# A change to a kernel

A Trainium2 kernel in raw Bass. Each change is traced through the code before it is run; then its result is given, and at the end why.

## The inputs

From the reference program:

~~~python
D_MODEL = 1024
BATCH = 1
SEQ = 512
DEPTH = 1
DEC_BATCH = 8
DEC_SEQ = 4
PAST_LEN = 256
PAGE_SIZE = 128
HEAD_DIM = 64
NSA_HEADS = D_MODEL // 128
NSA_KV_HEADS = 2
DSA_HEADS = D_MODEL // 128
DSA_KV_HEADS = 2
N_NSA_KV = 6
CMP_BLOCK = 32
CMP_STRIDE = 16
CMP_HIDDEN = 2 * HEAD_DIM
SEL_BLOCK = 64
N_SEL = 16
WINDOW = 512
IDX_HEADS = 4
IDX_DIM = 64
DSA_TOPK_MAX = 256
ROPE_THETA = 10000.0
Q_BLOCK = 128
EPS = 1e-6
NEG = -1e30
FORCED_SCORE = 1e4
IN_WIDTHS = (
    NSA_HEADS * HEAD_DIM,
    N_NSA_KV * NSA_KV_HEADS * HEAD_DIM,
    NSA_HEADS * 3,
    NSA_HEADS * HEAD_DIM,
    DSA_HEADS * HEAD_DIM,
    2 * DSA_KV_HEADS * HEAD_DIM,
    IDX_HEADS * IDX_DIM,
    IDX_DIM,
    IDX_HEADS,
    DSA_HEADS * HEAD_DIM,
    2 * D_MODEL,
)
IN_TOTAL = sum(IN_WIDTHS)
kernel_name = 'nsa_dsa_gated_hybrid_step'
_drawn_inputs = setup_inputs
def setup_inputs(seed: int = 0) -> dict:
    key = jax.random.key(seed)
    ks = jax.random.split(key, 20)
    f32 = jnp.float32
    n_pages = PAST_LEN // PAGE_SIZE
    n_used = DEC_BATCH * n_pages
    n_pool = n_used + (n_used + 3) // 4
    wb = min(WINDOW, PAST_LEN)
    width = NSA_HEADS * HEAD_DIM
    def nrm(k, shape, s=1.0):
        return jax.random.normal(k, shape, f32) * s
    page_table = jax.random.permutation(ks[0], n_pool)[:n_used].reshape(DEC_BATCH, n_pages).astype(jnp.int32)
    return {
        'x_prompt': nrm(ks[1], (BATCH, SEQ, D_MODEL)),
        'x_sample': nrm(ks[2], (DEC_BATCH, DEC_SEQ, D_MODEL)),
        'cache_nsa_kv': nrm(ks[3], (DEPTH, n_pool, PAGE_SIZE, 4, NSA_KV_HEADS, HEAD_DIM)),
        'cache_dsa_kv': nrm(ks[4], (DEPTH, n_pool, PAGE_SIZE, 2, DSA_KV_HEADS, HEAD_DIM)),
        'cache_dsa_idx_k': nrm(ks[5], (DEPTH, n_pool, PAGE_SIZE, IDX_DIM)),
        'state_nsa_win_kv': nrm(ks[6], (DEPTH, DEC_BATCH, wb, 2, NSA_KV_HEADS, HEAD_DIM)),
        'page_table': page_table,
        'c_prompt': nrm(ks[7], (BATCH, D_MODEL)),
        'c_sample': nrm(ks[8], (DEC_BATCH, D_MODEL)),
        'norm_g': 1.0 + nrm(ks[9], (DEPTH, D_MODEL), 0.02),
        'w_ada': nrm(ks[10], (DEPTH, D_MODEL, 3 * D_MODEL), 0.5 * D_MODEL ** -0.5),
        'b_ada': nrm(ks[11], (DEPTH, 3 * D_MODEL), 0.01),
        'w_in': nrm(ks[12], (DEPTH, D_MODEL, IN_TOTAL), D_MODEL ** -0.5),
        'cmp_pe': nrm(ks[13], (DEPTH, 2, CMP_BLOCK, HEAD_DIM), 0.1),
        'cmp_w1': nrm(ks[14], (DEPTH, 2, CMP_BLOCK * HEAD_DIM, CMP_HIDDEN), (CMP_BLOCK * HEAD_DIM) ** -0.5),
        'cmp_w2': nrm(ks[15], (DEPTH, 2, CMP_HIDDEN, HEAD_DIM), CMP_HIDDEN ** -0.5),
        'w_up_nsa': nrm(ks[16], (DEPTH, width, D_MODEL), width ** -0.5),
        'w_up_dsa': nrm(ks[17], (DEPTH, DSA_HEADS * HEAD_DIM, D_MODEL), (DSA_HEADS * HEAD_DIM) ** -0.5),
        'w_out': nrm(ks[18], (DEPTH, D_MODEL, D_MODEL), D_MODEL ** -0.5),
        'final_g': 1.0 + nrm(ks[19], (D_MODEL,), 0.02),
    }
def setup_inputs(seed=0):
    import zlib
    import numpy as np
    out = dict(_drawn_inputs(seed))
    spreads = {}
    factors = {'cache_nsa_kv': 4.409,
     'cache_dsa_kv': 2.688,
     'cache_dsa_idx_k': 3.016,
     'norm_g': 2.921,
     'b_ada': 4.218,
     'cmp_pe': 8.0,
     'cmp_w1': 3.86,
     'cmp_w2': 3.099,
     'final_g': 2.84}
    for name, (base, spread) in spreads.items():
        noise = np.random.default_rng([zlib.crc32(name.encode()), seed]).standard_normal(out[name].shape)
        drawn = base * np.exp(spread * noise) if base else spread * noise
        out[name] = jnp.asarray(drawn.astype(out[name].dtype))
    for name, factor in factors.items():
        out[name] = (out[name] * factor).astype(out[name].dtype)
    return out
~~~

## The kernel

This version passes the check below. Parts that the changes do not touch are left out, as marked.

~~~python
import math
from contextlib import ExitStack
import concourse.bass as bass
from concourse import mybir
F32 = mybir.dt.float32
F32R = mybir.dt.float32r
I32 = mybir.dt.int32
ALU = mybir.AluOpType
ACT = mybir.ActivationFunctionType
AX = mybir.AxisListType
P = 128
D = 1024
KT = D // P
SEQ = 512
NSEQ, NEW = 8, 4
NS = NSEQ * NEW
TOK = SEQ + NS
# ... lines 18 to 20 left out
NT = 5
HD = 64
# ... lines 23 to 41 left out
STG = [0, 1, 0, 1, 2, 0]
# ... lines 43 to 45 left out
PLAIN, ROT, DSAQ = range(3)
# ... lines 47 to 64 left out
    for kind, n, e in (("mod", (4, 0), "a"), ("qi", 0, "a"), ("modT", (4, 0), "v"), ("qi", 1, "v"), ("ki", 0, "a"),
                       ("si", 0, "v")):
        add(1, kind, n, e)
    for kind, n, e in (("cmpT", 0, "v"), ("cmpT", 1, "a"), ("k", SLC, "a"), ("kn", SLC, "v"), ("ikT", 0, "a"),
                       ("ikT", 1, "v")):
# ... lines 70 to 82 left out
    for kind, n, e in (("qs", ROT, "v"), ("hid", 0, "a"), ("mod", (4, 1), "a"), ("ck", 0, "v"), ("modT", (4, 1), "v")):
# ... lines 84 to 88 left out
    for kind, n, e in (("qs", DSAQ, "v"), ("hid", 1, "a"), ("mod", (5, 0), "a"), ("cvp", 0, "v"), ("cvs", 0, "a"),
                       ("modT", (5, 0), "v")):
        add(4, kind, n, e)
    for kind, n, e in (("mod", (5, 1), "a"), ("selx", 0, "a"), ("selx", 1, "a"), ("modT", (5, 1), "v"),
                       ("grow", 0, "v"), ("grow", 1, "v"), ("k", WIN, "a"), ("kn", WIN, "v")):
# ... lines 94 to 130 left out
LAST_OF = {owner(u): i for i, u in enumerate(UNITS) if REAL[i]}
FIRST_OF = {w: min(i for i, u in enumerate(UNITS) if REAL[i] and owner(u) == w) for w in LAST_OF}
SAMPLE_OWNERS = [w for w in range(len(OWNERS)) if OWNERS[w][0] in "ND"]
# ... lines 134 to 147 stand in the diff
        LOADS.extend([("w", job, 0), *extra, ("w", job, 1)])
    LOADS.append(("w", 6, 0))
    LOADS.extend(("kv", b, T) for b, T in KV_ORDER)
    LOADS.append(("w", 6, 1))
    for job in range(7, len(JOBS)):
        weights(job)
_plan_loads()
TILES = (4, 0, 1, 2, 3)
# ... lines 156 to 168 stand in the diff
        return 2 + LOADS[i][2]
# ... lines 170 to 176 stand in the diff
        return 0 if LOADS[i][2] else THIRD_SLOT
    return i % SLOTS
def before_in_slot(i):
    return max((k for k in range(i) if slot(k) == slot(i)), default=None)
LOAD_AT = {key: i for i, key in enumerate(LOADS)}
# ... lines 182 to 188 left out
TAB = {}
def _table_columns():
    at = 0
# ... lines 192 to 197 left out
NTAB = _table_columns()
TAB_A = TAB["mrow"][0]
def tables():
# ... lines 201 to 219 left out
    s4, g, j, tt = p // 32, p % 32 // 16, p % 16 // 4, p % 4
    ks, kt = np.arange(NS) // NEW, np.arange(NS) % NEW
# ... lines 222 to 244 left out
def spread(ap, at, n):
    dims = [list(d) for d in ap.ap]
    return bass.AP(ap.tensor, ap.offset, dims[:at] + [[0, n]] + dims[at:])
def build(nc, a, o):
    ctx = ExitStack()
    with ctx:
        def sb(name, shape, dt=F32, st=ctx):
            return st.enter_context(nc.sbuf_tensor(name, shape, dt))
        def sem(name):
            return ctx.enter_context(nc.semaphore(name))
        tab = sb("tab", [P, NTAB])
        def tb(name, rows=P):
            return tab[0:rows, TAB[name][0]:TAB[name][1]]
        ident = tb("ident")
        hT = [sb(f"hT_{n}", [P, KT, TOK], F32R) for n in ("hi", "lo")]
        stage = [sb(f"stage{i}", [P, 2048]) for i in range(SLOTS)]
        whl = [[sb(f"w_{n}{i}", [P, 2, 512], F32R) for i in range(2)] for n in ("hi", "lo")]
        cT = sb("cT", [P, KT, 32])
        gateT = sb("gateT", [P, KT, 9])
        mS = sb("b_ada_merged_samples", [P, KT, 2 * NS])
        bada = mS[0:24, 0:2, :].rearrange("p k n -> p (k n)")
        mS = mS[:, :, 0:NS]
        gates = sb("gates", [P, NT, 24])
# ... lines 268 to 274 stand in the diff
        top8 = sb("top8", [P, 8])
        abc = ExitStack()
# ... lines 277 to 299 left out
        w2 = sb("cmp_w2", [P, 2, HD], F32, ab)
# ... lines 301 to 304 left out
        AB = sb("mod_AB", [P, 2, KT, 9], F32, ab)
        hS = sb("h_samples", [P, KT, NS], F32, ab)
# ... lines 307 to 320 left out
        oz = [sb(f"oz_{n}", [P, 8, TOK], F32R, oz_only) for n in ("hi", "lo")]
# ... lines 322 to 330 left out
        mT = [sb(f"mT_{n}", [P, KT, TOK], F32R, d) for n in ("hi", "lo")]
# ... lines 332 to 335 left out
        sumsT = [sb(f"h_sums_{n}", [P, 3, 4, 272], F32R, seven_only) for n in ("hi", "lo")]
# ... lines 337 to 341 left out
        xs = stg[:, :, :].rearrange("p a n -> p (a n)")[:, 0:NT * D].rearrange("p (t n) -> p t n", t=NT)
        mod = stg[:, 2, 0:2048]
# ... lines 344 to 352 left out
        iqz = qT[DSAQ][:, 0, :]
        iqa = qT[DSAQ][0:HD, 2, 0:P]
        gateS = sg2[:, :, :].rearrange("p a n -> p (a n)")[:, 0:2 * P]
        gate_p = zs[:, :, :].rearrange("p a n -> p (a n)")[:, 0:D].rearrange("p (k n) -> p k n", k=KT)
        mod_part = relu_d[:, 0, :]
        psum = ctx.enter_context(nc.psum_tensor("psum", [P, 8, 512], F32))
        bank = [psum[:, i, :] for i in range(8)]
        in_tab, in_tab2, in_c, in_small, in_w2, in_cached = sem("in_tab"), sem("in_tab2"), sem("in_c"), sem("in_small"), sem("in_w2"), sem("in_cached")
# ... lines 361 to 367 stand in the diff
        act_step, dve_step, pool_step = sem("act_step"), sem("dve_step"), sem("pool_step")
        zeroed = sem("zeroed")
        csilu, c_turned, cT_made = sem("csilu"), sem("c_turned"), sem("cT_made")
        small_made = sem("small_made")
# ... lines 372 to 378 stand in the diff
        aux_done, aux_act, aux_dve = sem("aux_done"), sem("aux_act"), sem("aux_dve")
        score_added = sem("score_added")
        sdots_weighted, sel_made = sem("sdots_weighted"), sem("sel_made")
        stored = {n: sem(f"stored_{n}") for n in ("idx", "kv", "dkv", "win", "old", "y")}
        s_done, masked, exped = sem("scores_done"), sem("masked"), sem("exped")
        r_made, scaled = sem("r_made"), sem("scaled")
        pt_done, pt_copied = sem("pt_done"), sem("pt_copied")
        pv_done, o_copied = sem("pv_done"), sem("o_copied")
        oS_laid, oS_turned = sem("oS_laid"), sem("oS_turned")
# ... lines 388 to 398 left out
        def arrived(eng, key):
            i = LOAD_AT[key]
            eng.wait_ge(loaded[slot(i)], 16 * sum(dmas_of(LOADS[k]) for k in range(i + 1) if slot(k) == slot(i)))
        def staged(key):
            if key[:2] == ("w", LAST):
                return w_last[:, key[2], :]
            return ring[slot(LOAD_AT[key])]
# ... lines 406 to 434 left out
        for kind, _ in G_JOBS:
            tiles = NT if kind == "y" else 4
# ... lines 437 to 469 left out
        def piece(n):
            job = max(j for j in range(len(JOBS)) if FIRST[j] <= n)
            q = n - FIRST[job]
            w = T_JOBS[JOBS[job][1]][1] if JOBS[job][0] == "T" else 512
            if job in BY_SEVEN:
                return ("w", job, OPERANDS[q][0]), OPERANDS[q][1], w
            return ("w", job, q // 2), q % 2, w
# ... lines 477 to 500 left out
        def split_views(n, which):
            key, half, w = piece(n)
            kind = JOBS[key[1]][0]
            dst, hi = w_part(which, n, w), w_part(0, n, w)
            if key[1] in BY_SEVEN:
                return [(dst, weights(*key[1:], half), hi)]
            if kind == "T" or kind == "y":
                return [(dst, staged(key)[:, 2 * w * half:2 * w * half + 2 * w], hi)]
            m = {"z": 64, "un": 256, "ud": 256}.get(kind, P)
            src = staged(key)[:, :].rearrange("p (k n) -> p k n", n=2 * m)[:, :, half * m:half * m + m]
            return [(dst.rearrange("p (k n) -> p k n", n=m), src, hi.rearrange("p (k n) -> p k n", n=m))]
        def blocks_of(job):
            return 2 if JOBS[job][0] in ("un", "ud") else 1
        def h_part(x, k):
            return x[:, k, 0:SEQ] if k < KT else x[:, :, SEQ:TOK]
        def h_flat(i, k):
            return (rope_b, relu_d)[i // 2 % 2][:, i % 2, :] if k < KT else hS[:, :, :]
# ... lines 518 to 574 left out
        block = ctx.enter_context(nc.Block())
        @block.sync
        def _(sp):
            sp.dma_start(c_raw[0:1, :], a["c_prompt"]).then_inc(in_c, 16)
            sp.dma_start(c_raw[1:9, :], a["c_sample"]).then_inc(in_c, 16)
            sp.dma_start(tab[:, 0:TAB_A], a["tables"][:, 0:TAB_A]).then_inc(in_tab, 16)
            sp.dma_start(ng8, a["norm_g"].rearrange("l (k p) -> (l k) p", p=P)).then_inc(in_small, 16)
            sp.dma_start(pe32, a["cmp_pe"][0].rearrange("s (i r) d -> (s i) (r d)", r=2)).then_inc(in_small, 16)
            sp.dma_start(bada, a["b_ada"].rearrange("l (r p) -> (l r) p", p=P)).then_inc(in_small, 16)
            sp.dma_start(pages[:, :], a["page_table"].rearrange("s n -> (s n)").rearrange("(a n) -> a n", a=1)).then_inc(in_pages, 16)
            page_of = {}
            def page(i):
                return sp.value_load(pages[0:1, i:i + 1], min_val=0, max_val=a["cache_nsa_kv"].shape[1] - 1)
# ... lines 588 to 594 stand in the diff
                    pg = bass.ds(page(n), 1)
                    if step == 0:
                        at = 4 * (n // 4) + 2 * (n % 2) + n // 2 % 2
                        sp.dma_start(cached[:, HD * at:HD * at + HD],
# ... lines 599 to 605 left out
            for i, key in enumerate(LOADS):
# ... lines 607 to 614 left out
                elif former is not None:
                    old = LOADS[former]
                    if old[0] == "w":
                        sp.wait_ge(lo_made, FIRST[old[1]] + pieces_of_load(*old[1:]))
                        if old[1] in SAMPLED:
                            sp.wait_ge(q_done, 2 * SAMPLED.index(old[1]) + old[2] + 1)
                    elif old[0] == "kv":
                        sp.wait_ge(pv_done, ORD[UNITS.index(("S", *old[1:]))] + 1)
                    elif old[0] == "cmpw":
# ... lines 624 to 633 stand in the diff
                    if job in ("un", "ud"):
                        w = a["w_up_nsa" if job == "un" else "w_up_dsa"][0]
                        for g in range(2):
                            sp.dma_start(st[64 * g:64 * g + 64, :].rearrange("p (j n) -> p j n", j=4),
                                         w[256 * g:256 * g + 256, 512 * c:512 * c + 512]
                                         .rearrange("(j d) n -> d j n", j=4)).then_inc(loaded[s], 16)
# ... lines 640 to 648 left out
                    if job == "z":
                        v = st[:, :].rearrange("p (k g n) -> p k g n", k=KT, g=2)
                        for g in range(2):
                            lo = at + 256 * g + P * e
                            sp.dma_start(v[:, :, g, :], w[:, lo:lo + P].rearrange("(k p) n -> p k n", p=P))\
                                .then_inc(loaded[s], 16)
                    elif job in ("mn", "md"):
                        sp.dma_start(st[:, :].rearrange("p (k n) -> p k n", k=KT),
                                     w[:, at + 256 * e:at + 256 * e + 256].rearrange("(k p) n -> p k n", p=P))\
                            .then_inc(loaded[s], 16)
                    else:
# ... lines 660 to 665 stand in the diff
                                 .rearrange("(k p) n -> p k n", p=P)).then_inc(loaded[s], 16)
                elif kind == "cmpw":
                    sp.dma_start(st[:, :].rearrange("p (i n) -> p i n", i=16),
                                 a["cmp_w1"][0][x].rearrange("(i p) n -> p i n", p=P)).then_inc(loaded[s], 16)
                else:
                    v = st[:, :].rearrange("p (n c) -> p n c", n=8)
                    if x == WIN:
                        sp.dma_start(v, a["state_nsa_win_kv"][0, 4 * e:4 * e + 4]
                                     .rearrange("s (h p) x g d -> p (s h) (x g d)", p=PAGE)).then_inc(loaded[s], 16)
# ... lines 675 to 679 left out
            for t in TILES:
                dst = o["y_s"].rearrange("s t n -> (s t) n") if t == 4 else o["y_p"][0, P * t:P * t + P]
# ... lines 682 to 690 left out
        def _(pool):
# ... lines 692 to 695 left out
            pool.memset(rT[:, :, R_PE[1]:R_ALL], 0.0).then_inc(zeroed, 1)
# ... lines 697 to 701 left out
                    .then_inc(stored[name], 16)
                pool.dma_start(sample, stg[0:NS, buf, 4 * 512 + m[0]:4 * 512 + m[1]]).then_inc(stored[name], 16)
# ... lines 704 to 720 stand in the diff
                                   a["state_nsa_win_kv"][0, :, NEW:PAST].rearrange("s w x g d -> s (w x g d)"))\
                        .then_inc(stored["old"], 16)
                for n in before_evac(job):
                    if n < POOL_SPLITS:
                        split_lo(n)
                c0, H = ROPED[job]
                for t in TILES:
                    r = rows(t)
                    n = NT * job + place(t)
                    dst = stg[0:r, STG[job], 512 * t + c0:512 * t + c0 + HD * H]
                    rb = rope_b[0:r, n % 2, 0:HD * H]
                    if t == 4 and job in BY_QUARTERS:
                        dst, rb = stg_quarters(STG[job]), rope_b[:, n % 2, 0:P]
# ... lines 734 to 785 left out
        def _(pe):
            mm = pe.matmul
# ... lines 788 to 793 left out
            for k in range(KT):
                last = pe.transpose(bank[5][:, 9 * k:9 * k + 9], rb_all[0:9, P * k:P * k + P], ident[0:9, 0:9])
            last.then_inc(c_turned, 1)
            pe.wait_ge(in_small, 48)
# ... lines 798 to 872 stand in the diff
                    left = mS
                    pe.wait_ge(mT_lo, 4 * e + 4)
# ... lines 875 to 952 left out
            def by_seven(job):
# ... lines 954 to 956 left out
                def product(q, out, moving, first, last):
                    left = [w_part(x, n + q, 512).rearrange("p (k n) -> p k n", k=4) for x in range(2)]
                    for k in range(4):
# ... lines 960 to 963 left out
                        for tile in range(2):
                            for x, m in ((0, 0), (1, 0), (0, 1)):
                                done = mm(out[:, tile, :], left[x][:, k, P * tile:P * tile + P], moving[m][:, k, :],
                                          start=(first and k + x + m == 0), stop=(last and k == 3 and m == 1),
                                          skip_group_check=True)
# ... lines 969 to 991 left out
            def feature_major(job):
# ... lines 993 to 995 left out
                tiles = KT // each
                for n in range(FIRST[job] + (job == G0), FIRST[job + 1]):
# ... lines 998 to 1001 left out
                    for x in range(each):
# ... lines 1003 to 1015 left out
                        for k in range(tiles):
                            mov = [y[:, k + (4 if kind == "ud" else 0), :] for y in (oz if each == 2 else hT)]
                            for w, m in ((0, 0), (1, 0), (0, 1)):
                                for h in range(2):
                                    last = mm(out[:, h, :], left[w][:, k, P * x:P * x + P], halves(mov[m])[:, h, :],
                                              start=(k == 0 and w + m == 0), stop=(k == tiles - 1 and m == 1),
                                              skip_group_check=True)
# ... lines 1023 to 1031 left out
            def aux(slot):
                for i, (at, kind, n, _) in enumerate(AUX):
                    if at != slot:
                        continue
                    out = bank[5 + i % 3]
                    if i >= 3:
# ... lines 1038 to 1044 stand in the diff
                            last = mm(out[:, 16 * k:16 * k + 9], mod_part[:, P * k:P * k + P], tb("gsel"),
                                      start=True, stop=True)
                    elif kind == "qi":
# ... lines 1048 to 1137 left out
                    elif kind == "selx":
                        pe.wait_ge(sel_made, 1)
                        last = mm(out[:, 0:NKS], tb("expand", NS)[:, P * n:P * n + P], scoreS[:, :], start=True,
                                  stop=True)
                    elif kind == "grow":
                        pe.wait_ge(t_act, act_tiles(J_WIN, 3))
# ... lines 1144 to 1157 stand in the diff
            def banks_free(u):
                read = 0
# ... lines 1160 to 1170 left out
            def scores(u):
# ... lines 1172 to 1184 left out
                elif kind == "P":
                    parts = pieces_of(unit)
                    for k, (br, t, c0) in enumerate(parts):
                        left = qT[ROT if br < DSA else DSAQ][:, unit[2], P * t:P * t + P]
                        n = P * (t + 1)
                        for g in range(2):
                            half = slice(64 * g, 64 * g + 64)
# ... lines 1192 to 1329 left out
        def _(act):
            A = act.activation
            told = {}
            latest = []
            def tell(s):
                told[id(s)] = told.get(id(s), 0) + 1
                latest[:] = [s, told[id(s)]]
                return s, 1
            def own():
                if latest:
                    act.wait_ge(*latest)
            def link(ins):
                ins.then_inc(*tell(act_step))
                own()
# ... lines 1344 to 1348 left out
            for t in range(NT):
# ... lines 1350 to 1352 left out
                A(rTs[0:rows(t), 0:4, :], xs[0:rows(t), t, :].rearrange("p (a n) -> p a n", a=4), ACT.Square,
                  accum_out=norm[0:rows(t), t:t + 1])\
                    .then_inc(*tell(squared))
            act.wait_ge(ms_made, 2)
# ... lines 1357 to 1368 stand in the diff
                    act.wait_ge(sum_made, 4 * BY_SEVEN.index(job) + OPERANDS[n - FIRST[job]][2])
                if n - FIRST[job] < 2:
                    act.wait_ge(piece_used, n - 1)
                else:
                    act.wait_ge(half_used, by_seven_before(n - 1))
                A(half_of(dst, 0), half_of(src, 0), ACT.Copy).then_inc(*tell(hi_half))
                own()
                act.wait_ge(piece_used, n - 1)
                A(half_of(dst, 1), half_of(src, 1), ACT.Copy).then_inc(*tell(hi_made))
            def split_hi(n):
                own()
                arrived(act, piece(n)[0])
                job = piece(n)[0][1]
                if job in BY_SEVEN:
                    halves_hi(job, n)
                    return
                if n >= FIRST[LAST]:
                    act.wait_ge(piece_used, FIRST[LAST - 1])
                elif n >= 2:
                    act.wait_ge(piece_used, n - 1)
# ... lines 1389 to 1416 stand in the diff
                    for h in range(4):
                        last = A(iwr[NS * h:NS * h + NS, :], bank[4][NS * h:NS * h + NS, P + h:P + h + 1], ACT.Copy)
                elif job == J_KV:
                    for q in (0, 1, 3):
                        A(st[:, P * q:P * q + P], quarter[q], ACT.Copy)
# ... lines 1422 to 1430 left out
            def read_tiles(job):
                if not ACT_READS[job]:
                    return
                if job == J_KV:
# ... lines 1435 to 1441 stand in the diff
                    act.wait_ge(aux_done, aux_last_read(J_NQ))
                for t in TILES:
# ... lines 1444 to 1447 left out
                    st = stg[0:r, STG[job], 512 * t:512 * t + 512]
# ... lines 1449 to 1616 left out
            for job in range(G0, len(JOBS)):
# ... lines 1618 to 1653 left out
                if kind == "y":
                    for n in before_evac(job):
                        split_hi(n)
                    for i, t in enumerate(TILES):
# ... lines 1658 to 1662 left out
                        if c:
                            own()
                            act.wait_ge(y_ms, i + 1)
                            A(norm[0:r, 18 + t:19 + t], norm[0:r, 2 * t + 1:2 * t + 2], ACT.Sqrt, scale=1.0 / D,
                              bias=norm[0:r, 12 + t:13 + t]).then_inc(*tell(y_root))
# ... lines 1668 to 1674 left out
        def _(dve):
            told = {}
            latest = []
            def tell(s):
                told[id(s)] = told.get(id(s), 0) + 1
                latest[:] = [s, told[id(s)]]
                return s, 1
            def own():
                if latest:
                    dve.wait_ge(*latest)
            def link(ins):
                ins.then_inc(*tell(dve_step))
                own()
            tt, ts, stt, cp = dve.tensor_tensor, dve.tensor_scalar, dve.scalar_tensor_tensor, dve.tensor_copy
            dve.wait_ge(c_turned, 1)
# ... lines 1690 to 1702 stand in the diff
            dve.wait_ge(rooted, 1)
            link(dve.reciprocal(norm[:, 24:28], norm[:, 16:20]))
            link(dve.reciprocal(norm[0:NS, 28:29], norm[0:NS, 20:21]))
            for t in range(NT):
# ... lines 1707 to 1767 stand in the diff
                if piece(n)[0][1] in BY_SEVEN:
                    (dst, src, hi), = split_views(n, 1)
                    arrived(dve, piece(n)[0])
                    dve.wait_ge(hi_half, by_seven_before(n + 1))
                    tt(half_of(dst, 0), half_of(src, 0), half_of(hi, 0).bitcast(F32), ALU.subtract)\
                        .then_inc(*tell(lo_half))
                    own()
                    dve.wait_ge(hi_made, n + 1)
                    tt(half_of(dst, 1), half_of(src, 1), half_of(hi, 1).bitcast(F32), ALU.subtract)\
                        .then_inc(*tell(lo_made))
                    return
                dve.wait_ge(hi_made, n + 1)
                arrived(dve, piece(n)[0])
                for dst, src, hi in split_views(n, 1):
                    last = tt(dst, src, hi.bitcast(F32), ALU.subtract)
                last.then_inc(*tell(lo_made))
# ... lines 1784 to 1826 left out
            def aux(slot):
                for i, (at, kind, n, e) in enumerate(AUX):
# ... lines 1829 to 1844 left out
                    if kind == "sdots":
                        aux_wait(dve, "sdots", 0)
                        dve.wait_ge(t_act, act_tiles(J_IDX, 3))
                        ts(relu_s[:, :], relu_s[:, :], iwr[:, 0:1], None, ALU.mult).then_inc(*tell(sdots_weighted))
# ... lines 1849 to 1851 left out
                    if kind == "modT":
                        dve.wait_ge(aux_done, i + 1)
                        own()
                        c, e = n
# ... lines 1856 to 1862 stand in the diff
                        continue
                    if kind == "ck":
# ... lines 1865 to 1875 left out
                    elif kind == "si":
# ... lines 1877 to 1880 left out
                        for r in range(2):
                            half = iqz[HD * r:HD * r + HD, NEW * r:P]
                            dst = bass.AP(half.tensor, half.offset,
# ... lines 1884 to 2230 left out
~~~

## The check

Each version is built for the chip and then run in the instruction-level simulator with its race detector on. The run must end, and the outputs must be finite and agree with the reference within bounds. A version can fail by a data race, a semaphore race, a deadlock, NaN or inf, wrong values, a read of memory that it has not written, or a refusal by the build. The simulator fills memory that was never written with NaN and refuses most reads of bytes that still belong to an earlier tile.

## Change 1, to the kernel above

~~~diff
--- before.py
+++ after.py
@@ -134,14 +134,16 @@
 KV_ORDER = [(u[1], u[2]) for u in UNITS if u[0] == "K"]
 def kv_slot(b, T):
     return KV_ORDER.index((b, T)) % 2
+MODS = [(0, 0), (2, 0), (0, 1), (2, 1), (1, 0), (3, 0), (1, 1), (3, 1)]
 LOADS = []
 def _plan_loads():
     def weights(job):
         LOADS.extend(("w", job, e) for e in range(loads_of(job)))
-    for c, e in ((0, 0), (2, 0), (1, 1), (3, 1)):
-        LOADS.extend(("ada", c, h) for h in range(2))
-        if c >= 2:
-            LOADS.append(("w", 0, e))
+    LOADS.append(("w", 0, 0))
+    for i, (c, e) in enumerate(MODS):
+        LOADS.append(("ada", c, e))
+        if i == 4:
+            LOADS.append(("w", 0, 1))
     for job, extra in ((1, [("ada", 4, 0)]), (2, []),
                        (3, [("cmpw", 0, 0), ("ada", 4, 1)]),
                        (4, [("cmpw", 1, 0), ("ada", 5, 0)]), (5, [("ada", 5, 1)])):
@@ -156,13 +158,11 @@
 SAMPLED = [i for i, x in enumerate(JOBS) if x[0] in "Ty"]
 SAMPLES_AT = {SAMPLED[-2]: (1, 3)}
 SLOTS = 2
-CHUNKS = (0, 2, 1, 3)
 FIRST_SLOTS, N_FIRST = 4, 10
 THIRD_SLOT = 8
-MOD_BANK = {0: 5, 2: 6, 1: 4, 3: 5}
-X_BANK = (0, 1, 2, 3, 6, 4, 5, 7)
-ADA_SLOT = {0: (0, 1), 2: (2, 3), 1: (6, 7), 3: (0, 1)}
-H_ORDER = [0, 1, 2, 3, 4, 5, KT, 6, 7]
+X_BANK = (0, 1, 5, 6, 5, 6, 5, 6)
+ADA_SLOT = dict(zip(MODS, (0, 1, 2, 3, 0, 1, 6, 7)))
+H_ORDER = [0, 1, 2, 3, 4, 5, 6, KT, 7]
 CACHED_BEFORE = [("w", 1, 1), ("w", 3, 0), ("cmpw", 1, 0)]
 def slot(i):
     if LOADS[i][:2] == ("w", len(JOBS) - 1):
@@ -170,7 +170,7 @@
     if LOADS[i][:2] == ("w", 0):
         return FIRST_SLOTS + LOADS[i][2]
     if i < N_FIRST:
-        return ADA_SLOT[LOADS[i][1]][LOADS[i][2]]
+        return ADA_SLOT[LOADS[i][1:]]
     if LOADS[i][0] == "w" and LOADS[i][1] >= BY_SEVEN[0]:
         if JOBS[LOADS[i][1]][0] in ("un", "ud"):
             return 1
@@ -268,7 +268,7 @@
         grow = sb("gate_rows", [P, 2, 3])
         gtmp = sb("gate_tmp", [P, 24])
         gT = sb("norm_gT", [P, KT])
-        bT = sb("b_adaT", [P, 3, KT])
+        bT = sb("b_adaT", [P, KT])
         norm = sb("norm_stats", [P, 32])
         stats = sb("softmax_stats", [P, 4, 16])
         pages = sb("page_row", [1, NSEQ * NPAGE], I32)
@@ -361,7 +361,6 @@
         in_x = [sem(f"in_x{t}") for t in range(NT)]
         in_pages = sem("in_pages")
         loaded = [sem(f"loaded{i}") for i in range(THIRD_SLOT + 1)]
-        pe_freed = sem("pe_freed")
         hi_made, lo_made = sem("hi_made"), sem("lo_made")
         piece_used = sem("piece_used")
         hi_half, lo_half, half_used = sem("hi_half"), sem("lo_half"), sem("half_used")
@@ -372,7 +371,6 @@
         mod_done, mod_copied = sem("mod_done"), sem("mod_copied")
         ab_done, ab_made = sem("ab_done"), sem("ab_made")
         squared, ms_made, rooted, xn_made = sem("squared"), sem("ms_made"), sem("rooted"), sem("xn_made")
-        x_copied = [sem(f"x_copied_{n}") for n in ("act", "dve")]
         x_turned, xs_turned, h_made, h_hi, h_lo = sem("x_turned"), sem("xs_turned"), sem("h_made"), sem("h_hi"), sem("h_lo")
         t_done, t_dve, t_act, q_done = sem("t_done"), sem("t_dve"), sem("t_act"), sem("q_done")
         roped = sem("roped")
@@ -588,7 +586,7 @@
             def cached_rows(step):
                 if step == 0:
                     sp.wait_ge(in_pages, 16)
-                    sp.wait_ge(mod_done, CHUNKS.index(1) + 1)
+                    sp.wait_ge(mod_done, MODS.index((1, 1)) + 1)
                 else:
                     sp.wait_ge(aux_done, AUX_AT[("ikT", 1) if step == 1 else ("raw", (0, 3))] + 1)
                 for n in range(16):
@@ -624,10 +622,8 @@
                         sp.wait_ge(aux_done, AUX_AT[("hid", old[1])] + 1)
                     elif old[1] >= 4:
                         sp.wait_ge(aux_done, AUX_AT[("mod", old[1:])] + 1)
-                    elif old[2]:
-                        sp.wait_ge(mod_done, CHUNKS.index(old[1]) + 1)
                     else:
-                        sp.wait_ge(pe_freed, CHUNKS.index(old[1]) + 1)
+                        sp.wait_ge(mod_done, MODS.index(old[1:]) + 1)
                 st = staged(key)
                 if kind == "w":
                     job, c = JOBS[x]
@@ -660,6 +656,11 @@
                         sp.dma_start(st[:, 0:4 * n].rearrange("p (k n) -> p k n", k=4),
                                      w[512 * e:512 * e + 512, at:at + n].rearrange("(k p) n -> p k n", p=P))\
                             .then_inc(loaded[s], 16)
+                elif kind == "ada" and x < 4:
+                    at = 512 * x + 256 * e
+                    sp.dma_start(st[:, :].rearrange("p (k n) -> p k n", k=KT),
+                                 a["w_ada"][0][:, at:at + 256].rearrange("(k p) n -> p k n", p=P))\
+                        .then_inc(loaded[s], 16)
                 elif kind == "ada":
                     sp.dma_start(st[:, :].rearrange("p (k n) -> p k n", k=4),
                                  a["w_ada"][0][512 * e:512 * e + 512, 512 * x:512 * x + 512]
@@ -704,17 +705,14 @@
             def split_lo(n):
                 pool.wait_ge(hi_made, n + 1)
                 arrived(pool, piece(n)[0])
-                if n >= 2:
-                    pool.wait_ge(piece_used, n - 1)
+                pool.wait_ge(piece_used, n - 1)
                 for dst, src, hi in split_views(n, 1):
                     last = pool.tensor_tensor(dst, src, hi.bitcast(F32), ALU.subtract)
                 last.then_inc(lo_made, 1)
-            split_lo(0)
-            split_lo(1)
-            pool.wait_ge(mod_done, CHUNKS.index(1) + 1)
-            pool.memset(iqz, 0.0).then_inc(zeroed, 1)
             split_lo(2)
             split_lo(3)
+            pool.wait_ge(mod_done, MODS.index((3, 1)) + 1)
+            pool.memset(iqz, 0.0).then_inc(zeroed, 1)
             for job in range(6):
                 if job == 1:
                     pool.dma_start(o["win_s"][0, :, 0:PAST - NEW].rearrange("s w x g d -> s (w x g d)"),
@@ -798,75 +796,101 @@
             pe.transpose(bank[6][:, 0:8], ng8, ident[0:8, 0:8])
             pe.transpose(bank[6][:, 8:40], pe32, ident[0:32, 0:32])
             pe.transpose(bank[6][:, 40:64], bada, ident[0:24, 0:24]).then_inc(c_turned, 1)
-            def modulation(c, e, out, alone):
+            def bias():
+                mm(bank[7][:, 0:256], bada, spread(ident[0:24, 0:2 * KT], 2, 16), start=True, stop=False,
+                   skip_group_check=True)
+            def block(i):
+                c, e = MODS[i]
+                arrived(pe, ("ada", c, e))
+                if i:
+                    pe.wait_ge(mod_copied, i)
+                w = staged(("ada", c, e))[:, :].rearrange("p (k n) -> p k n", k=KT)
+                at = 256 * (c // 2)
+                for k in range(KT):
+                    r = 32 * (k % 4)
+                    last = mm(bank[4][r:r + 32, at:at + 256], cT[:, k, :], w[:, k, :], start=(k < 4), stop=(k >= 4),
+                              skip_group_check=True)
+                last.then_inc(mod_done, 1)
+            def modulation(c, e, out):
                 arrived(pe, ("ada", c, e))
                 w = staged(("ada", c, e))[:, :].rearrange("p (k n) -> p k n", k=4)
                 for k in range(4):
                     last = mm(out[32 * k:32 * k + 32, :], cT[:, 4 * e + k, :], w[:, k, :],
-                              start=(alone or e == 0), stop=(alone or e == 1), skip_group_check=True)
+                              start=True, stop=True, skip_group_check=True)
                 return last
             def turn_x(k):
+                if k >= 4:
+                    pe.wait_ge(h_made, k - 1)
                 for t in range(4):
                     last = pe.transpose(bank[X_BANK[k]][:, P * t:P * t + P], xs[:, t, P * k:P * k + P], ident)
                 last.then_inc(x_turned, 1)
-            def turn_first_half(t):
+            def turn_first(t):
                 pe.wait_ge(xn_made, t + 1)
-                for k in range(4):
-                    last = pe.transpose(bank[k][:, P * t:P * t + P], xs[:, t, P * k:P * k + P], ident)
+                for k in range(2):
+                    last = pe.transpose(bank[X_BANK[k]][:, P * t:P * t + P], xs[:, t, P * k:P * k + P], ident)
                     if t == 3:
                         last.then_inc(x_turned, 1)
             pe.wait_ge(cT_made, 1)
             pe.wait_ge(small_made, 1)
-            def turn_mod(w, half):
-                pe.wait_ge(mod_copied, 2 * half + w + 1)
-                if half and not w:
-                    pe.wait_ge(ab_made, 1)
-                for k in range(4 * half, 4 * half + 4):
-                    last = mm(bank[7][:, 16 * (w * KT + k):16 * (w * KT + k) + 9],
-                              mod[:, D * w + P * k:D * w + P * k + P], tb("gsel"), start=True, stop=True)
-                if w:
-                    last.then_inc(ab_done, 1)
-            def first_job(k):
+            def turn_mod(j):
+                if j:
+                    pe.wait_ge(ab_made, j)
+                pe.wait_ge(mod_copied, 2 * j + 2)
+                for w in range(2):
+                    for k in (2 * j, 2 * j + 1):
+                        last = mm(bank[7][:, 16 * (w * KT + k):16 * (w * KT + k) + 9],
+                                  mod[:, D * w + P * k:D * w + P * k + P], tb("gsel"), start=False, stop=True,
+                                  skip_group_check=True)
+                last.then_inc(ab_done, 1)
+            def first_job(k, tiles):
                 n, i = k // 2, k % 2
                 _, _, w = piece(n)
-                if not i:
-                    pe.wait_ge(lo_made, n + 1)
+                pe.wait_ge(lo_made, n + 1)
                 pe.wait_ge(h_lo, H_ORDER.index(k) + 1)
-                for t in range(4):
-                    if not k and t < 2:
-                        pe.wait_ge(x_copied[t], 1)
+                for t in tiles:
+                    if not k and t == 1:
+                        pe.wait_ge(h_made, 2)
                     last = three(bank[t][:, 0:w], [x[:, k, P * t:P * t + P] for x in hT],
                                  [w_part(x, n, w)[:, i * w:i * w + w] for x in range(2)], k == 0, k == KT - 1)
                     if k == KT - 1 and t < 3:
                         last.then_inc(t_done, 1)
-                if i:
+                if i and 3 in tiles:
                     last.then_inc(piece_used, 1)
-            modulation(0, 0, bank[5], False).then_inc(pe_freed, 1)
-            modulation(0, 1, bank[5], False).then_inc(mod_done, 1)
+            block(0)
+            block(1)
             for t in range(4):
-                turn_first_half(t)
-            modulation(2, 0, bank[6], False).then_inc(pe_freed, 1)
-            turn_mod(0, 0)
-            modulation(2, 1, bank[6], False).then_inc(mod_done, 1)
+                turn_first(t)
             pe.wait_ge(xn_made, NT)
             for k in range(KT):
                 last = pe.transpose(bank[7][:, 256 + NS * k:256 + NS * k + NS], xs[0:NS, 4, P * k:P * k + P],
                                     ident[0:NS, 0:NS])
             last.then_inc(xs_turned, 1)
-            turn_mod(1, 0)
+            bias()
+            turn_mod(0)
+            turn_x(2)
+            turn_x(3)
+            block(2)
+            first_job(0, (0, 2, 3, 1))
+            block(3)
+            first_job(1, (0, 1))
+            turn_mod(1)
+            first_job(1, (2, 3))
+            block(4)
             turn_x(4)
-            modulation(1, 0, bank[4], False).then_inc(pe_freed, 1)
-            first_job(0)
-            modulation(1, 1, bank[4], False).then_inc(mod_done, 1)
-            first_job(1)
-            modulation(3, 0, bank[5], False).then_inc(pe_freed, 1)
-            turn_mod(0, 1)
             turn_x(5)
-            modulation(3, 1, bank[5], False).then_inc(mod_done, 1)
-            first_job(2)
-            turn_mod(1, 1)
+            first_job(2, range(4))
+            block(5)
+            first_job(3, (0, 1))
+            turn_mod(2)
+            first_job(3, (2, 3))
+            block(6)
             turn_x(6)
-            first_job(3)
+            first_job(4, range(4))
+            block(7)
+            turn_x(7)
+            first_job(5, (0, 1))
+            turn_mod(3)
+            first_job(5, (2, 3))
             def samples(job, e):
                 left = hS
                 if JOBS[job] == ("y", 0):
@@ -1038,7 +1062,7 @@
                         e = AUX[i - 3][3]
                         pe.wait_ge(aux_act if e == "a" else aux_dve, sum(x[3] == e for x in AUX[:i - 2]))
                     if kind == "mod":
-                        last = modulation(*n, out, True)
+                        last = modulation(*n, out)
                     elif kind == "modT":
                         aux_wait(pe, "mod", n)
                         for k in range(4):
@@ -1144,14 +1168,11 @@
                         last = mm(out[:, 0:24], tb("expand", NS)[:, P * n:P * n + P], gates[0:NS, 4, :], start=True,
                                   stop=True)
                     last.then_inc(aux_done, 1)
-            first_job(4)
+            first_job(6, range(4))
             pe.wait_ge(h_made, H_ORDER.index(KT) + 1)
-            turn_x(7)
-            first_job(5)
             samples(0, 0)
             samples(0, 1)
-            first_job(6)
-            first_job(7)
+            first_job(7, range(4))
             pe.wait_ge(in_tab2, 16)
             for job in range(1, G0):
                 token_major(job, hT)
@@ -1357,12 +1378,11 @@
             A(norm[:, 16:20], norm[:, 8:12], ACT.Sqrt)
             A(norm[0:NS, 20:21], norm[0:NS, 12:13], ACT.Sqrt).then_inc(*tell(rooted))
             def copy_mod(i):
-                c = CHUNKS[i]
+                c, e = MODS[i]
                 act.wait_ge(mod_done, i + 1)
-                if i == 3:
-                    act.dma_start(tab[:, TAB_A:NTAB], a["tables"][:, TAB_A:NTAB]).then_inc(in_tab2, 16)
-                    act.dma_start(w2[:, :, :], a["cmp_w2"][0].rearrange("s p d -> p s d")).then_inc(in_w2, 16)
-                A(mod[:, 512 * c:512 * c + 512], bank[MOD_BANK[c]][:, :], ACT.Copy).then_inc(*tell(mod_copied))
+                at = 512 * c + 256 * e
+                A(mod[:, at:at + 256], bank[4][:, 256 * (c // 2):256 * (c // 2) + 256], ACT.Copy)\
+                    .then_inc(*tell(mod_copied))
             def halves_hi(job, n):
                 (dst, src, _), = split_views(n, 0)
                 if OPERANDS[n - FIRST[job]][2]:
@@ -1389,28 +1409,33 @@
                 for dst, src, _ in split_views(n, 0):
                     last = A(dst, src, ACT.Copy)
                 last.then_inc(*tell(hi_made))
-            def h_high(i):
-                k = H_ORDER[i]
+            def h_high(k):
+                i = H_ORDER.index(k)
                 act.wait_ge(h_made, i + 1)
                 own()
                 A(h_part(hT[0], k), h_flat(i, k), ACT.Copy).then_inc(*tell(h_hi))
+            told[id(hi_made)] = 2
             copy_mod(0)
             copy_mod(1)
-            act.wait_ge(x_turned, 2)
-            A(h_flat(0, 0), bank[X_BANK[0]][:, :], ACT.Copy)
-            A(h_flat(1, 1), bank[X_BANK[1]][:, :], ACT.Copy).then_inc(*tell(x_copied[0]))
-            split_hi(0)
-            split_hi(1)
-            for i in range(4):
-                h_high(i)
+            h_high(0)
+            h_high(1)
             copy_mod(2)
             copy_mod(3)
+            h_high(2)
+            h_high(3)
             split_hi(2)
+            copy_mod(4)
+            copy_mod(5)
             h_high(4)
             h_high(5)
             split_hi(3)
-            for i in range(6, KT + 1):
-                h_high(i)
+            copy_mod(6)
+            copy_mod(7)
+            act.dma_start(tab[:, TAB_A:NTAB], a["tables"][:, TAB_A:NTAB]).then_inc(in_tab2, 16)
+            act.dma_start(w2[:, :, :], a["cmp_w2"][0].rearrange("s p d -> p s d")).then_inc(in_w2, 16)
+            h_high(6)
+            h_high(KT)
+            h_high(7)
             def read_samples(job, st):
                 quarter = [bank[4][NS * q:NS * q + NS, 0:P] for q in range(4)]
                 if job == J_IDX:
@@ -1435,7 +1460,7 @@
                     act.wait_ge(x_turned, KT)
                     act.wait_ge(xs_turned, 1)
                 if job == J_NQ:
-                    act.wait_ge(ab_done, 2)
+                    act.wait_ge(ab_done, 4)
                 if job == J_DKV:
                     act.wait_ge(aux_done, aux_last_read(J_NQ))
                 if job == J_WIN:
@@ -1690,13 +1715,17 @@
             dve.wait_ge(zeroed, 1)
             cp(cT[:, :, 0:9], bank[5][:, 0:72].rearrange("p (k n) -> p k n", k=KT)).then_inc(*tell(cT_made))
             dve.wait_ge(c_turned, 2)
-            link(cp(gT[:, :], bank[6][:, 0:8]))
-            cp(bT[:, 0, :], bank[6][:, 40:48])
-            stt(out=bT[:, 1, :], in0=bank[6][:, 48:56], scalar=1.0, in1=gT[:, :], op0=ALU.add, op1=ALU.mult)
-            cp(bT[:, 2, :], bank[6][:, 56:64])
+            cp(gT[:, :], bank[6][:, 0:8])
+            cp(bT[:, :], bank[6][:, 56:64])
             cp(rT[:, :, R_PE[0]:R_PE[0] + 2], bank[6][:, 8:24].rearrange("p (m i) -> p i m", i=8))
             cp(rT[:, :, R_PE[1]:R_PE[1] + 2], bank[6][:, 24:40].rearrange("p (m i) -> p i m", i=8))\
                 .then_inc(*tell(small_made))
+            for n in range(2):
+                (dst, src, hi), = split_views(n, 1)
+                arrived(dve, piece(n)[0])
+                cp(hi, src).then_inc(*tell(hi_made))
+                own()
+                tt(dst, src, hi.bitcast(F32), ALU.subtract).then_inc(*tell(lo_made))
             dve.wait_ge(squared, NT)
             ts(norm[:, 8:12], norm[:, 0:4], 1.0 / D, EPS, ALU.mult, ALU.add).then_inc(*tell(ms_made))
             ts(norm[0:NS, 12:13], norm[0:NS, 4:5], 1.0 / D, EPS, ALU.mult, ALU.add).then_inc(*tell(ms_made))
@@ -1707,61 +1736,43 @@
                 r = rows(t)
                 ts(xs[0:r, t, :], xs[0:r, t, :], norm[0:r, 24 + t:25 + t], None, ALU.mult).then_inc(*tell(xn_made))
             dve.wait_ge(small_made, 1)
-            dve.wait_ge(x_turned, 4)
-            cp(h_flat(2, 2), bank[X_BANK[2]][:, :])
-            cp(h_flat(3, 3), bank[X_BANK[3]][:, :]).then_inc(*tell(x_copied[1]))
-            def make_ab(half):
-                dve.wait_ge(ab_done, half + 1)
-                mod_ps = bank[7][:, 0:256].rearrange("p (w k n) -> p w k n", w=2, k=KT)[:, :, 4 * half:4 * half + 4, 0:9]
-                ks = slice(4 * half, 4 * half + 4)
-                tt(AB[:, 1, ks], mod_ps[:, 1], spread(gT[:, ks], 2, 9), ALU.mult).then_inc(*tell(dve_step))
-                tt(AB[:, 0, ks], mod_ps[:, 0], spread(bT[:, 0, ks], 2, 9), ALU.add)
+            def make_ab(j):
+                dve.wait_ge(ab_done, j + 1)
+                ks = slice(2 * j, 2 * j + 2)
+                mod_ps = bank[7][:, 0:256].rearrange("p (w k n) -> p w k n", w=2, k=KT)[:, :, ks, 0:9]
+                cp(AB[:, 0, ks], mod_ps[:, 0])
+                stt(out=AB[:, 1, ks], in0=mod_ps[:, 1], scalar=1.0, in1=spread(gT[:, ks], 2, 9), op0=ALU.add,
+                    op1=ALU.mult).then_inc(*tell(ab_made))
                 own()
-                tt(AB[:, 1, ks], AB[:, 1, ks], spread(bT[:, 1, ks], 2, 9), ALU.add).then_inc(*tell(ab_made))
-                dve.wait_ge(ab_made, half + 1)
-            def lo_of_h(i):
+            def lo_of_h(k):
                 own()
+                i = H_ORDER.index(k)
                 dve.wait_ge(h_hi, i + 1)
-                k = H_ORDER[i]
                 tt(h_part(hT[1], k), h_flat(i, k), h_part(hT[0], k).bitcast(F32), ALU.subtract).then_inc(*tell(h_lo))
-            def make_h(i):
-                k = H_ORDER[i]
-                if k == KT:
-                    dve.wait_ge(xs_turned, 1)
-                    own()
-                    tmp = h_flat(i, k).rearrange("p k (s t) -> p k s t", s=NSEQ)
-                    link(tt(tmp, bank[7][:, 256:256 + KT * NS].rearrange("p (k s t) -> p k s t", k=KT, s=NSEQ),
-                            spread(AB[:, 1, :, 1:9], 3, NEW), ALU.mult))
-                    tt(tmp, tmp, spread(AB[:, 0, :, 1:9], 3, NEW), ALU.add).then_inc(*tell(h_made))
+            def make_h(k):
+                dve.wait_ge(x_turned, k + 1)
+                own()
+                ts(h_flat(H_ORDER.index(k), k), bank[X_BANK[k]][:, :], AB[:, 1, k, 0:1], AB[:, 0, k, 0:1], ALU.mult,
+                   ALU.add).then_inc(*tell(h_made))
+            def make_h_samples():
+                dve.wait_ge(xs_turned, 1)
+                own()
+                tmp = hS[:, :, :].rearrange("p k (s t) -> p k s t", s=NSEQ)
+                link(tt(tmp, bank[7][:, 256:256 + KT * NS].rearrange("p (k s t) -> p k s t", k=KT, s=NSEQ),
+                        spread(AB[:, 1, :, 1:9], 3, NEW), ALU.mult))
+                tt(tmp, tmp, spread(AB[:, 0, :, 1:9], 3, NEW), ALU.add).then_inc(*tell(h_made))
+            for j in range(4):
+                make_ab(j)
+                make_h(2 * j)
+                if j == 3:
+                    make_h_samples()
                 else:
-                    if k < 2:
-                        dve.wait_ge(x_copied[0], 1)
-                    elif k >= 4:
-                        dve.wait_ge(x_turned, k + 1)
-                    own()
-                    x = h_flat(i, k) if k < 4 else bank[X_BANK[k]][:, :]
-                    ts(h_flat(i, k), x, AB[:, 1, k, 0:1], AB[:, 0, k, 0:1], ALU.mult, ALU.add)\
-                        .then_inc(*tell(h_made))
-            make_ab(0)
-            make_h(0)
-            make_h(1)
-            lo_of_h(0)
-            make_h(2)
-            make_h(3)
-            lo_of_h(1)
-            lo_of_h(2)
-            lo_of_h(3)
-            make_ab(1)
-            make_h(4)
-            make_h(5)
-            lo_of_h(4)
-            lo_of_h(5)
-            make_h(6)
-            make_h(7)
-            lo_of_h(6)
-            make_h(8)
-            lo_of_h(7)
-            lo_of_h(8)
+                    make_h(2 * j + 1)
+                lo_of_h(2 * j)
+                if j == 3:
+                    lo_of_h(KT)
+                    make_h(2 * j + 1)
+                lo_of_h(2 * j + 1)
             dve.wait_ge(in_tab2, 16)
             def split_lo(n):
                 own()
@@ -1856,7 +1867,7 @@
                         dst = gateT[:, 4 * (c - 4):4 * (c - 4) + 4, :]
                         part_t = src[:, 0:64].rearrange("p (k n) -> p k n", k=4)[:, :, 0:9]
                         if e == 0:
-                            b = spread(bT[:, 2, 4 * (c - 4):4 * (c - 4) + 4], 2, 9)
+                            b = spread(bT[:, 4 * (c - 4):4 * (c - 4) + 4], 2, 9)
                             tt(dst, part_t, b, ALU.add).then_inc(*tell(aux_dve))
                         else:
                             tt(dst, dst, part_t, ALU.add).then_inc(*tell(aux_dve))
~~~

### Trace

1. The hunks in order.
- Load plan: `MODS` lists eight (c, e) blocks. `LOADS` starts with `("w", 0, 0)`, then the blocks, with `("w", 0, 1)` after the fifth.
- Constants: `X_BANK`, `ADA_SLOT` and `H_ORDER` change. `CHUNKS` and `MOD_BANK` go.
- `bT` shrinks to [P, KT]. `pe_freed` and `x_copied` go.
- SP: `cached_rows(0)` and the slot waits use `mod_done` indexed by `MODS`. A new [P, 8, 256] load form appears for c < 4.
- Pool: it splits only pieces 2 and 3 at the start, and the `iqz` memset waits for `mod_done` 8.
- PE: `bias`, `block`, `turn_first` and a new `turn_mod` appear, `first_job` takes tiles, and the order is new. Banks 0 to 7 are touched.
- ACT: copies come from bank 4, `told[id(hi_made)] = 2` is set, the order is new, and `ab_done` 4 is awaited.
- DVE: it splits pieces 0 and 1, and `make_ab`, `make_h` and the sample part are rewritten. The gate bias reads the smaller `bT`.

2. Loads. There are eight blocks and two weight loads, so ten, which equals `N_FIRST`. Slots are 4 for w00; 0, 1, 2, 3 for the first four blocks; 0 for (1,0); 5 for w01; 1 for (3,0); 6 for (1,1); 7 for (3,1). The reload of slot 0 waits `mod_done` 1 and that of slot 1 waits 2. Index 10, `("w",1,0)`, takes slot 0 after `mod_done` 5, and index 11 takes slot 1 after 6. The load shape is 8 × 256 = 2048 columns, a full slot. `bada` has rows 0-7 for shift and 8-15 for scale.

3. Aliases of slots 6 and 7. These slots now stay live until `block(6)` and `block(7)`. `cached_rows(0)` waits for `mod_done` 7, which frees slot 6 but not slot 7; the `iqz` memset waits for 8. Does `cached` reach into slot 7? The views are in left-out lines, so the printed code cannot say. The differing thresholds fit `cached` in slot 6 and `iqz` in slot 7. The DMA of `w2` sits after `copy_mod(7)`, hence after `mod_done` 8.

4. `block(i)` in bank 4. For k = 0..3 `start=True` lands in quadrants 0..3, and k = 4..7 accumulate there. The Trainium skill's PSUM page says that a start clears bits over the bank and the written quadrants, but not data. Block 1 at columns 256:512 therefore leaves block 0's sum intact. Each block waits `mod_copied` i, so the ACT read of block i-1 is finished and no collision on bank 4 arises. `copy_mod(i)` writes columns 512c+256e. `turn_mod(j)` reads 256j and 1024+256j after `mod_copied` 2j+2: for j = 0 blocks (0,0) and (2,0), for j = 3 blocks (1,1) and (3,1), the last two. All match.

5. The bias in bank 7. `bias()` computes `bada`.T times a repeated identity, so column 16r+n gets bias row r, for r 0..15. The moving operand is [24, 16, 16] and the output [128, 256]. Both hold 256 elements in a partition, below 512. Whether the builder compares ranks is not shown. The start clears the bits of columns 256:512 too, but those hold finished transposes and nothing accumulates there. `turn_mod` with `start=False` then finds bits set in 0:256 and adds. No later start strikes bank 7 before `turn_mod(3)`. `bada` lives in `mS`, whose printed use as samples is in job `("y", 0)`.

6. `make_ab`. `cp` gives AB[0] = shift + bias, and `stt` gives (scale + bias + 1)·g, the old formula. Only one input is in PSUM. `turn_mod(j)` waits `ab_made` j, so the DVE reads of bank 7 precede the next PE write. `make_h` calls `own()`, which waits for `ab_made`, so the pointer scalars are not stale. `gT` is covered by `small_made`.

7. The x banks. Banks 5 and 6 were read for `cT` and the small tensors, and PE waits `cT_made` and `small_made` first. `turn_x(4)` waits `h_made` 3, which is `make_h(2)` having left bank 5; `turn_x(5)` waits 4; `turn_x(7)` waits 6. `first_job(0)` on bank 0 waits `h_lo` 1, after `make_h(0)`; tile 1 waits `h_made` 2. Tiles 2 and 3 have had no reader.

8. The h order. DVE emits h 0..6, samples, 7; lo emits 0..6, KT, 7; ACT hi emits 0..6, KT, 7. All equal `H_ORDER`, and KT is number 8. In `h_flat`, i = 4 reuses `rope_b` half 0 after `lo_of_h(0)`, i = 6 reuses `relu_d` half 0 after `lo_of_h(2)`, and i = 8 reuses `rope_b` half 0 after `lo_of_h(4)`. `mod_part` shares `relu_d` half 0, but PE passes `h_lo` 9 in `first_job(7)` before the aux products, so the overwrite is ordered.

9. Two engines on one semaphore. DVE raises `hi_made` to 1 and 2, ACT from 3. Can ACT's first come early? `split_hi(2)` follows `h_high(3)`, which waits `h_made` 4, emitted by DVE after both splits. For `lo_made`, Pool's third waits `hi_made` 3, so it too is later. ACT's count was set to 2, so its next `tell(hi_made)` counts 3. DVE's later count for `lo_made` depends on left-out lines: an absolute setting there would still hold, and an absent one cannot be judged.

10. Piece buffers. `piece_used` rises only when i = 1 and tile 3 is included: after `first_job(1,(2,3))`, `(3,(2,3))`, `(5,(2,3))` and 7, giving 1..4. `split_hi(2)` waits 1 and `split_hi(3)` waits 2. DVE's writes to pieces 0 and 1 are the first in `whl`, and both read the arrived w00. `t_done` comes from k = 7 for tiles 0..2, as before.

11. Deadlock walk. `block(3)` needs `mod_copied` 3; ACT gets there after `h_high(1)`, which needs only `turn_mod(0)`. `turn_mod(1)` needs copy 4, after block 3. `block(5)` needs copy 5, which follows `split_hi(2)` and `piece_used` 1, already emitted; its h 2 and 3 need `turn_mod(1)` and the earlier `turn_x` calls. `block(7)` needs copy 7, after `split_hi(3)` on `piece_used` 2, from `first_job(3,(2,3))`, earlier on PE. `first_job(4)` needs `lo_made` 3, from Pool after `split_hi(2)`. `turn_mod(3)` needs copy 8, after block 7. `first_job(6)` needs `lo_made` 4 and `h_lo` 7, both reachable. The `h_made` 8 wait needs `turn_mod(3)`. No cycle closes. Pool's wait for `mod_done` 8 stands after its splits, so it holds no one back.

12. Names and tail. The local `def block` in the PE function shadows the outer object only there. `ab_done` 4 protects `mod` before J_NQ's write. Aux banks are touched after `h_made` 8, when bank 7 has been read.

13. Weighing. No printed line yields a fault. The riskiest access is the accumulation of `turn_mod` on `bias` in bank 7, closed by the single start there and `pe.wait_ge(ab_made, j)`. The remaining doubts are the hidden alias of `cached` and the hidden DVE count for `lo_made`, both of which would show as a race. The forecast is a pass.

Verdict before the run: it passes the check (chance of passing: 80 in 100).

### Result

The version passed the check. It also gave the right result on a Trainium2 chip.

## Why change 1 passed

A near version failed with a data race:

~~~text
PsumBankConflict: PSUM bank conflict (core 0): DVE READ(psum) and the earlier Activation READ(psum) both use PSUM bank 0, partitions 0-31, and nothing orders them: the earlier instruction is Activation instruction #16 and engine DVE is only synchronized with Activation instructions through #15.
Prior Instruction I-6063 : ACT Activation wait:S[x_turned]>=1 out=[dt.float32r@hT_hi_set:[[4352, 128], [1, 512]]] in=[dt.float32@psum_set:[[4096, 128], [1, 512]], dt.float32@mod_AB_set:[[144, 128], [1, 1]], dt.float32@mod_AB_set+72:[[144, 128], [1, 1]], 0] func=ActivationFunctionType.Identity  update:S[h_hi]++1
[cut]
~~~

From that version to this one:

~~~diff
--- before.py
+++ after.py
@@ -821,5 +821,4 @@
             def turn_x(k):
                 if k >= 4:
-                    pe.wait_ge(h_hi, k - 1)
                     pe.wait_ge(h_made, k - 1)
                 for t in range(4):
@@ -852,5 +851,4 @@
                     if not k and t == 1:
                         pe.wait_ge(h_made, 2)
-                        pe.wait_ge(h_hi, 2)
                     last = three(bank[t][:, 0:w], [x[:, k, P * t:P * t + P] for x in hT],
                                  [w_part(x, n, w)[:, i * w:i * w + w] for x in range(2)], k == 0, k == KT - 1)
@@ -1413,8 +1411,8 @@
                 last.then_inc(*tell(hi_made))
             def h_high(k):
-                act.wait_ge(ab_made, k // 2 + 1)
-                act.wait_ge(x_turned, k + 1)
-                A(h_part(hT[0], k), bank[X_BANK[k]][:, :], ACT.Identity, scale=AB[:, 1, k, 0:1], bias=AB[:, 0, k, 0:1])\
-                    .then_inc(*tell(h_hi))
+                i = H_ORDER.index(k)
+                act.wait_ge(h_made, i + 1)
+                own()
+                A(h_part(hT[0], k), h_flat(i, k), ACT.Copy).then_inc(*tell(h_hi))
             told[id(hi_made)] = 2
             copy_mod(0)
@@ -1437,6 +1435,5 @@
             act.dma_start(w2[:, :, :], a["cmp_w2"][0].rearrange("s p d -> p s d")).then_inc(in_w2, 16)
             h_high(6)
-            act.wait_ge(h_made, H_ORDER.index(KT) + 1)
-            A(h_part(hT[0], KT), h_flat(0, KT), ACT.Copy).then_inc(*tell(h_hi))
+            h_high(KT)
             h_high(7)
             def read_samples(job, st):
@@ -1768,9 +1765,12 @@
                 make_ab(j)
                 make_h(2 * j)
+                if j == 3:
+                    make_h_samples()
+                else:
+                    make_h(2 * j + 1)
                 lo_of_h(2 * j)
                 if j == 3:
-                    make_h_samples()
                     lo_of_h(KT)
-                make_h(2 * j + 1)
+                    make_h(2 * j + 1)
                 lo_of_h(2 * j + 1)
             dve.wait_ge(in_tab2, 16)
~~~

The easiest break was two engines reading one x bank in PSUM. Here `make_h` on DVE is the only printed reader of `bank[X_BANK[k]]`. ACT's `h_high` does `act.wait_ge(h_made, i + 1)` and copies `h_flat(i, k)`, which is not a PSUM bank. PE then needs only the DVE read to finish: `pe.wait_ge(h_made, k - 1)` before banks 5 and 6 are turned again, and `h_lo` 1 or `h_made` 2 before `first_job(0, ...)` writes banks 0 and 1.

In the near version `h_high` read `bank[X_BANK[k]]` itself, after `ab_made` and `x_turned`. The message prints that read as I-6063, waiting `x_turned` >= 1 on bank 0, so it is `h_high(0)`. The DVE partner is not named by id and is likely `make_h(0)`. Both became ready on the same events, and DVE had no wait on that ACT read. The added `pe.wait_ge(h_hi, ...)` lines held PE back, not DVE.

The rule comes from the message (same bank, partitions 0-31, nothing orders them) and from the Trainium skill's PSUM page, which counts read against read as a collision. The passing version also ran right on the chip; the near version's chip run is not shown.

The trace in hindsight. The forecast was right. Step 7 decided it for the x banks: recounted, `turn_x(4)`, `(5)` and `(7)` wait `h_made` 3, 4 and 6, each covering the previous DVE read of bank 5 or 6. It never said that ACT reads no x bank, and step 13 ranked the bias sum in bank 7 as riskiest, so the near fault was only partly closed. Step 3 guessed the alias of `cached` and `iqz` from the thresholds 7 and 8; step 9 left the later DVE count of `lo_made` to left-out lines. The pass shows no race from either in the simulator, and the correct chip output agrees with both, without showing the hidden lines.

To carry over. When a change lets ScalarE take its input straight from a PSUM bank that VectorE also reads, look for a wait between the two reads themselves. Waits that hold TensorE for both readers do not order them.
